# A change to a kernel

A Trainium2 kernel in raw Bass. Each change is traced through the code before it is run; then its result is given, and at the end why.

## The inputs

From the reference program:

~~~python
D_MODEL = 1024
BATCH = 1
SEQ = 512
DEPTH = 2
CHUNK = 64
N_A_LAYERS = DEPTH // 2
N_B_LAYERS = DEPTH - N_A_LAYERS
A_HEADS = 8
A_KEY_DIM = 128
A_VAL_DIM = D_MODEL // A_HEADS
A_FORGET_DIM = A_HEADS * A_KEY_DIM
A_IN_DIM = 2 * A_FORGET_DIM + 2 * D_MODEL
B_HEADS = 16
B_HEAD_DIM = D_MODEL // B_HEADS
B_DIM = B_HEADS * B_HEAD_DIM
B_PAST_CHUNKS = 8
B_BAND = (B_PAST_CHUNKS + 1) * CHUNK
REL_CLIP = 256
N_REL = REL_CLIP + CHUNK
FFN_DIM = -(-8 * D_MODEL // (3 * 256)) * 256
NORM_EPS = 1e-6
N_MOD = 6
MASK_VALUE = -1e30
MIN_FORGET = 1e-30
DEPTH_2 = 1
D_INNER = D_MODEL
M_WIDTH = D_INNER // 2
M_HEADS = 4
M_HEAD_DIM = M_WIDTH // M_HEADS
H_WIDTH = D_INNER - M_WIDTH
H_GROUPS = 8
HYENA_ORDER = 2
N_DIR = 2
CHUNK_2 = 128
FILTER_EMB = 33
FILTER_HIDDEN = 64
N_SIN = 3
DECAY_TARGET = 1e-2
FAST_DECAY_PCT = 0.3
SLOW_DECAY_PCT = 1.5
D_FF = 4 * D_MODEL
N_GATE = 2 * N_DIR * M_HEADS
EPS = 1e-6
OFF_MQ = 0
OFF_MK = OFF_MQ + M_WIDTH
OFF_HV = OFF_MK + M_WIDTH
def setup_inputs(seed=0):
    out = dict(first_inputs(seed))
    for name, value in second_inputs(seed + 1).items():
        if name != "x":
            out[name + "_2"] = value
    return out
def setup_inputs(seed=0):
    import zlib
    import numpy as np
    out = dict(_drawn_inputs(seed))
    spreads = {}
    factors = {'norm_mix': 6.774,
     'norm_ffn': 4.657,
     'a_out_norm': 7.838,
     'kv_norm': 8.0,
     'b_rel_bias': 2.927}
    for name, (base, spread) in spreads.items():
        noise = np.random.default_rng([zlib.crc32(name.encode()), seed]).standard_normal(out[name].shape)
        drawn = base * np.exp(spread * noise) if base else spread * noise
        out[name] = __import__('jax').numpy.asarray(drawn.astype(out[name].dtype))
    for name, factor in factors.items():
        out[name] = (out[name] * factor).astype(out[name].dtype)
    return out
~~~

## The kernel

This version passes the check below. Parts that the changes do not touch are left out, as marked.

~~~python
import itertools
import math
from contextlib import ExitStack
import concourse.bass as bass
from concourse import mybir
F32 = mybir.dt.float32
F32R = mybir.dt.float32r
I8 = mybir.dt.int8
ALU = mybir.AluOpType
ACT = mybir.ActivationFunctionType
AX = mybir.AxisListType
P = 128
SEQ = 512
D = 1024
KC = D // P
TB = SEQ // P
SLOT = 2048
A_HEADS = 8
# ... lines 19 to 23 left out
M_HEADS = 4
# ... lines 25 to 137 left out
def plan_outputs():
    first, ready, frees, used = {}, [], [], {}
    places, before, last = [], [], {}
    count = {"act": 0, "dve": 0}
    events = [0]
    def out(label, n, who, share=1, slots=(), banks=None):
        first.setdefault(label, len(ready))
        for i in range(n):
            if i % share == 0:
                count[who] += 1
            frees.append((who, count[who]))
            places.append(banks[i % len(banks)] if banks else len(places) % 4)
            before.append(last.get(places[-1]))
            last[places[-1]] = len(places) - 1
            events[0] += 1
            ready.append(events[0])
            if slots and (i + 1) % (n // len(slots)) == 0:
                used[W_AT[slots[(i + 1) // (n // len(slots)) - 1]]] = events[0]
# ... lines 156 to 163 left out
    for label, i in A_SLOTS:
# ... lines 165 to 171 left out
        else:
            out(f"v{i // 2}", 4, "act", slots=[(label, i)])
    out("wo0", 8, "dve", slots=[("wo0", i) for i in range(4)])
    def ffn(layer):
        for g in range(FFN_G + 1):
            if g < FFN_G:
                for i in (2 * g, 2 * g + 1):
                    out(f"fi{layer}_{i}", 2, "dve", 2, [(f"fi{layer}", i)])
            if g:
                out(f"fo{layer}_{g - 1}", 8, "dve", 1, [(f"fo{layer}", g - 1)])
    ffn("0")
    out("kk", 8, "act", slots=[("kk", i) for i in range(4)])
    for i in (0, 1):
        part(("vv", 2 * i))
        out(f"vv{i}", 4, "act", slots=[("vv", 2 * i + 1)])
    out("qq", 8, "act", slots=[("qq", i) for i in range(4)], banks=(0, 1))
    out("wo1", 8, "dve", slots=[("wo1", i) for i in range(4)], banks=(0, 1, 2, 3))
    ffn("1")
    out("mgate", 1, "dve", slots=[("mgate", 0)], banks=(5,))
# ... lines 191 to 197 stand in the diff
            out(f"fa{o}_{f}", 1, "act", slots=[("dft", 4 * o)] if f == 3 else ())
            out(f"fb{o}_{f}", 1, "dve", slots=[("dft", 4 * o + 1)] if f == 3 else ())
        part(("dft", 4 * o + 2))
        out(f"iy{o}", 4, "dve", slots=[("dft", 4 * o + 3)])
    out("wo2", 8, "dve", slots=[("wo2", i) for i in range(4)])
    for g in range(MLP_G + 1):
        if g < MLP_G:
# ... lines 205 to 208 left out
FIRST, READY, FREES, USED, PLACE, BEFORE = plan_outputs()
# ... lines 210 to 216 left out
U_SPEC, U_MIX0, U_YA, U_FFN0, U_KV, U_MIX1, U_O, U_FFN1, U_PRE2 = 0, 8, 16, 24, 32, 40, 48, 52, 60
# ... lines 218 to 226 left out
def build(nc, A, stop=None):
    hi_ring, raw_ring = 2, 3
    ctx = ExitStack()
    with ctx:
        def sb(name, shape, dt=F32):
            return ctx.enter_context(nc.sbuf_tensor(name, shape, dt))
        def sem(name):
            return ctx.enter_context(nc.semaphore(name))
        bank = [ctx.enter_context(nc.psum_tensor(f"bank{i}", [P, SEQ], F32)) for i in range(8)]
# ... lines 236 to 238 left out
        u_hi = sb("u_hi", [P, KC, SEQ], F32R)
        u_lo = sb("u_lo", [P, KC, SEQ], F32R)
# ... lines 241 to 248 left out
        zcol = sb("zcol", [P, 2])
        onec = sb("onec", [P, 1])
        ident = sb("ident", [P, P])
        ones = sb("ones", [P, P])
        lbt = sb("lbt", [P, 7, KC])
        rt = sb("rt", [P, 16])
        rc = sb("rc", [P, 16])
# ... lines 256 to 258 left out
        scr = sb("scr", [P, 8, SEQ])
        sq = [scr[:, 0, :], scr[:, 1, :]]
# ... lines 261 to 322 left out
        m_h = m_qk[:, 0:M_HEADS, :]
        m_v = view(ar(TB * HW), TB, HW)
        m_og = view(ar(M_HEADS * SEQ), M_HEADS, SEQ)
        m_w = view(ar(4 * 1280), 4, 1280)
        m_tri = view(ar(2 * P), 2, P)
        m_sel = view(ar(M_HEADS * P), M_HEADS, P)
        cv = view(ar(2 * SEQ), 2, SEQ)
        m_cc = ar(32)
        m_em = ar(32)
        m_rd = ar(16)
        m_dd = ar(16)
        g_all = cv[:, 1, :]
        cx = view(macc[:, :, :].rearrange("p a b -> p (a b)")[:, 0:2 * SEQ], 2, SEQ)
        R12 = macc[:, :, :].rearrange("p a b -> p (a b)")[:, 2 * SEQ:3 * SEQ]
        gi = scr[:, 0:2, :]
        gf = scr[:, 2:4, :]
# ... lines 339 to 344 stand in the diff
        h_tok = [view(ar(TB * HW), TB, HW) for _ in range(3)]
        h_A = view(ar(TB * HW), TB, HW)
        h_kA = view(ar(2 * HW), 2, HW)
        h_kB = view(ar(2 * HW), 2, HW)
        h_r = ar(32)
        h_m = ar(32)
        h_t = scr[:, 0:6, :]
        h_y = h_tok[0]
        spec_dram = nc.dram_tensor("spectra", (2, 2, TB, P, HW), F32).ap()
        raw_in = [sem(f"raw_in{i}") for i in range(raw_ring)]
        hi_done, lo_done = sem("hi_done"), sem("lo_done")
        m_hooked, m_pooled, m_step = sem("m_hooked"), sem("m_pooled"), sem("m_step")
        mod_sum, mod_col, acol_done = sem("mod_sum"), sem("mod_col"), sem("acol_done")
        product = sem("product")
        free = {"act": sem("out_free_act"), "dve": sem("out_free_dve")}
        gfree = {"act": sem("gram_free_act"), "dve": sem("gram_free_dve")}
        gram_ready = sem("gram_ready")
        vec_in, filt_in, x_in, mask_in, rel_in0, rel_in1, m_in = (
            sem(x) for x in ("vec_in", "filt_in", "x_in", "mask_in", "rel_in0", "rel_in1", "m_in"))
        rel_in = [rel_in0, rel_in1]
        rel_ready, mask_ready, taps_in = sem("rel_ready"), sem("mask_ready"), sem("taps_in")
        const_ready = sem("const_ready")
        cact_ready, lb_d, lb_e, lb_ready = sem("cact_ready"), sem("lb_d"), sem("lb_e"), sem("lb_ready")
        h_upd, sq_done, sq_add = sem("h_upd"), sem("sq_done"), sem("sq_add")
        n_col, n_root, n_diag, n_bc = (sem(x) for x in ("n_col", "n_root", "n_diag", "n_bc"))
        u_t, u_h, u_l = sem("u_t"), sem("u_h"), sem("u_l")
        g_h, g_l = sem("g_h"), sem("g_l")
        vlink, plink = sem("vlink"), sem("plink")
        f_red, f_sin, tap_done = sem("f_red"), sem("f_sin"), sem("tap_done")
        spec_ev = sem("spec_ev")
        spec_out = [sem("spec_out0"), sem("spec_out1")]
        a_keys, a_qf, a_lvl, a_os, a_yd, a_gated = (sem(x) for x in ("a_keys", "a_qf", "a_lvl", "a_os", "a_yd", "a_gated"))
        sg_done = sem("sg_done")
        at_s, at_sc, at_mx, at_e, at_p, at_tr, at_pt, at_v = (
            sem(x) for x in ("at_s", "at_sc", "at_mx", "at_e", "at_p", "at_tr", "at_pt", "at_v"))
        cv_y, cv_q, tr_done, tr_ev = (sem(x) for x in ("cv_y", "cv_q", "tr_done", "tr_ev"))
        ml_sum = sem("ml_sum")
        mg_q, mg_e, mg_l, mg_rows, mg_tr, mg_cc, mg_em = (
            sem(x) for x in ("mg_q", "mg_e", "mg_l", "mg_rows", "mg_tr", "mg_cc", "mg_em"))
# ... lines 384 to 389 stand in the diff
            sem(x) for x in ("hy_y", "hy_sq", "hy_rs", "hy_rt", "hy_n", "hy_tr", "hy_yf"))
        out_done = sem("out_done")
        p_col, p_mean, p_sq = (sem(x) for x in ("p_col", "p_mean", "p_sq"))
        fg_ready, p2_q, p2_rt, p2_rep, cv_d, og_done, mg_b = (
            sem(x) for x in ("fg_ready", "p2_q", "p2_rt", "p2_rep", "cv_d", "og_done", "mg_b"))
        block = ctx.enter_context(nc.Block())
        def vcol(name, i=0):
            return vec[:, VEC[name][0] + i:VEC[name][0] + i + 1]
# ... lines 398 to 403 left out
        def free_of(n):
            who, value = FREES[n]
            return free[who], value
# ... lines 407 to 437 left out
        def _(sp):
# ... lines 439 to 467 left out
        def _(pl):
            links = [0]
            def link(ins):
                ins.then_inc(plink, 1)
                links[0] += 1
                pl.wait_ge(plink, links[0])
# ... lines 474 to 520 left out
            for h in range(M_HEADS):
# ... lines 522 to 524 left out
                for d in range(2):
                    blocks = [m_w[:, 2 * (h % 2) + d, m_off[d][i]:] for i in range(TB)]
                    total = m_sum[:, d, :]
                    if d == 0:
# ... lines 529 to 531 left out
                        ins = pl.tensor_tensor(total[:, 3 * P:SEQ], total[:, 3 * P:SEQ], blocks[3][:, 0:P], ALU.add)
                    else:
# ... lines 534 to 536 left out
                        ins = pl.tensor_tensor(total[:, 0:P], total[:, 0:P], blocks[0][:, 0:P], ALU.add)
# ... lines 538 to 548 left out
        def _(pe):
            events = [0]
            def three(out, lh, ll, rh, rl, start, stop):
                pe.matmul(out, lh, rh, start=start, stop=False, skip_group_check=True)
                pe.matmul(out, lh, rl, start=False, stop=False, skip_group_check=True)
                return pe.matmul(out, ll, rh, start=False, stop=stop, skip_group_check=True)
            def complete(mm, n=None, slot=None):
                mm.then_inc(product, 1)
                events[0] += 1
                assert n is None or READY[n] == events[0], (n, READY[n], events[0])
                assert slot is None or USED[slot] == events[0], (slot, USED[slot], events[0])
            def claim(n):
                if BEFORE[n] is not None:
                    pe.wait_ge(*free_of(BEFORE[n]))
                return bank[PLACE[n]]
            def weights(label, i):
                w = W_AT[(label, i)]
                pe.wait_ge(lo_done, w + 1)
                return w, w_hi[w % hi_ring], w_lo[w % hi_ring]
# ... lines 568 to 593 left out
            def slot_std(label, i, first, count, nout=2, hook=None):
                w, hi, lo = weights(label, i)
                banks = [claim(first + j) for j in range(nout)]
                for k in range(KC):
                    wait_u(count + k + 1)
                    for j in range(nout):
                        c = k * 256 + j * P
                        mm = three(banks[j][:, :], hi[:, c:c + P], lo[:, c:c + P], u_hi[:, k, :], u_lo[:, k, :],
                                   k == 0, k == KC - 1)
                        if k == KC - 1:
                            complete(mm, first + j, w if j == nout - 1 else None)
                    if hook:
                        hook(k)
                mods(w)
            def slot_tok(label, i, first, count, hook=None):
                w, hi, lo = weights(label, i)
# ... lines 610 to 624 left out
            def slot_four(label, i, first, hi_src, lo_src, ready, start=True, stop=True):
                w, hi, lo = weights(label, i)
# ... lines 627 to 640 left out
            def slot_out(label, g, first, gcount):
                w, hi, lo = weights(label, g)
# ... lines 643 to 651 left out
            def mlp_slot(g):
                w, hi, lo = weights("mi", g)
                banks = [claim(FIRST[f"mi{g}"] + j) for j in range(2)]
# ... lines 655 to 692 left out
            for o in (0, 1):
# ... lines 694 to 713 left out
                w, hi, lo = weights("spec", 2 * o + 1)
# ... lines 715 to 813 left out
            def query_steps(i):
                w, hi, lo = weights("qq", i)
                banks = [claim(FIRST["qq"] + 2 * i + j) for j in range(2)]
# ... lines 817 to 825 left out
            def out_steps(i):
                w, hi, lo = weights("wo1", i)
                banks = [claim(FIRST["wo1"] + 2 * i + j) for j in range(2)]
# ... lines 829 to 837 left out
            def scores(g, j):
                if j == 0:
                    pe.wait_ge(*free_of(FIRST["qq"] + g))
# ... lines 841 to 870 left out
            pe.wait_ge(*free_of(FIRST["vv1"] + 3))
            queries = [query_steps(i) for i in range(1, 4)]
            outs = [out_steps(i) for i in range(4)]
            fill = {}
# ... lines 875 to 902 left out
            def two_norms(k):
# ... lines 904 to 911 left out
                if k == 4:
                    pe.wait_ge(n_diag, NORM["final"] + 1)
                    pe.matmul(bank[6][:, :], ones[:, :], diag[:, :, :], start=True, stop=True)
                    pe.matmul(bank[7][:, :], ones[:, :], diag2[:, :, :], start=True, stop=True).then_inc(n_bc, 1)
            slot_std("mgate", 0, FIRST["mgate"], U_PRE2, nout=1)
            for i in range(4):
                slot_std("mqk", i, FIRST["mqk"] + 2 * i, U_PRE2, hook=two_norms if i == 1 else None)
            pe.wait_ge(p2_rep, 1)
            pe.wait_ge(mg_rows, 1)
            for what in range(2):
                for d in range(2):
                    for j in range(TB):
                        c = (what * 8 + d * TB + j) * M_HEADS
                        rows = (gs if what == 0 else gt)[0:M_HEADS, d, j * P:(j + 1) * P]
                        mm = pe.transpose(bank[7][:, c:c + M_HEADS], rows, ident[0:M_HEADS, 0:M_HEADS])
# ... lines 927 to 947 stand in the diff
                    if n >= 2:
# ... lines 949 to 956 stand in the diff
                for d in range(2):
                    order = range(TB) if d == 0 else range(TB - 1, -1, -1)
                    for i in order:
                        a, z = (i * P, SEQ) if d == 0 else (0, (i + 1) * P)
                        o = m_off[d][i]
                        mm = pe.matmul(bank[4 + d][:, a:z], m_v[:, i, h * P:(h + 1) * P], m_w[:, 2 * (h % 2) + d, o:o + z - a],
                                       start=(i == order[0]), stop=(i == order[-1]), skip_group_check=True)
                    mm.then_inc(ml_num, 1)
                if h:
                    pe.wait_ge(ml_h, h)
                for d in range(2):
                    pe.wait_ge(ml_sum, 2 * h + d + 1)
                    for j in range(TB):
# ... lines 970 to 1007 stand in the diff
                    for name, w, hi, lo in (("fa", wa, hi_a, lo_a), ("fb", wb, hi_b, lo_b)):
                        n = FIRST[f"{name}{o}_{f}"]
                        b = claim(n)
                        for k in range(4):
                            pe.wait_ge(g_l, G_Z[o] + k + 1)
                            c = k * 512 + f * P
                            mm = three(b[:, :], hi[:, c:c + P], lo[:, c:c + P], g_hi[:, k, :], g_lo[:, k, :], k == 0, k == 3)
                        complete(mm, n, w if f == 3 else None)
                slot_four("dft", 4 * o + 2, FIRST[f"iy{o}"], u_hi[:, 0:4, :], u_lo[:, 0:4, :],
                          lambda k, o=o: (u_l, U_Y[o] + 2 * k + 1), stop=False)
                slot_four("dft", 4 * o + 3, FIRST[f"iy{o}"], u_hi[:, 4:8, :], u_lo[:, 4:8, :],
# ... lines 1019 to 1059 left out
        def _(act):
# ... lines 1061 to 1070 left out
            def ahead(label, i):
                feed(W_AT[(label, i)] + hi_ring - 1)
# ... lines 1073 to 1077 left out
            def squares(name, src, chunks=range(KC)):
                for c in chunks:
# ... lines 1080 to 1082 left out
                    act.activation(sq[c % 2], src[:, c, :], ACT.Square).then_inc(sq_done, 1)
            def root(n):
                act.wait_ge(n_col, n + 1)
                scale = 1.0 / P if 1 <= n <= A_HEADS else 1.0 / D
                act.activation(rt[:, 0:TB], bank[6][:, 0:TB], ACT.Sqrt, bias=zcol[:, 1:2], scale=scale).then_inc(n_root, 1)
            def upper_u(name, count, shift, reuse, between=None):
                fp = FROM_NORM[name]
                for c in range(KC):
                    act.wait_ge(u_t, fp + c + 1)
                    act.wait_ge(product, reuse(c))
                    act.activation(u_hi[:, c, :], tn[c % 4], ACT.Identity, bias=shift(c)).then_inc(u_h, 1)
# ... lines 1094 to 1108 left out
            for o in (0, 1):
# ... lines 1110 to 1125 left out
                def spectrum(f):
# ... lines 1127 to 1135 left out
                    else:
# ... lines 1137 to 1139 left out
                        src, scale = (b[0:1, :], 1.0 / (2 * SEQ)) if f == 0 else (spec_ny[0:1, :], 1.0)
# ... lines 1141 to 1262 left out
            def upper_o(g):
# ... lines 1264 to 1266 left out
                else:
                    act.wait_ge(product, used("qq", 3))
                    act.activation(u_hi[:, g, :], bank[6 + g % 2][:, :], ACT.Copy).then_inc(u_h, 1)
# ... lines 1270 to 1296 left out
            for c in range(KC):
                act.wait_ge(*finished("final", c))
                act.activation(u_hi[:, c, :], H[:, c, :], ACT.Identity, bias=zcol[:, 0:1], scale=fg[:, 0, c:c + 1]).then_inc(u_h, 1)
# ... lines 1300 to 1305 left out
            act.activation(rt[:, TB:2 * TB], rc[:, 3 * TB:4 * TB], ACT.Sqrt, bias=zcol[:, 1:2], scale=1.0 / D).then_inc(p2_rt, 1)
# ... lines 1307 to 1309 left out
            def middle_tap(n, c, count):
                act.wait_ge(*free_of(n))
                act.activation(cv[:, count % 2, :], cx[:, count % 2, :], ACT.Identity, bias=vcol("conv_b", c),
                               scale=vcol("conv_w", 20 + c)).then_inc(cv_y, 1)
            def query_key(c):
                act.wait_ge(cv_d, c + 1)
                act.activation(m_qk[:, c, :], cv[:, c % 2, :], ACT.Silu).then_inc(cv_q, 1)
            act.wait_ge(*free_of(FIRST["mgate"]))
            act.activation(g_all, g_all, ACT.Identity, bias=vcol("b_gates")).then_inc(mg_b, 1)
            ahead("mqk", 2)
            act.wait_ge(mg_q, 1)
            act.activation(gt[0:M_HEADS], gt[0:M_HEADS], ACT.Exp, scale=-1.0).then_inc(mg_e, 1)
            act.wait_ge(mg_e, 1)
            act.activation(gt[0:M_HEADS], gt[0:M_HEADS], ACT.Ln, bias=onec[0:M_HEADS, 0:1]).then_inc(mg_l, 1)
# ... lines 1324 to 1328 left out
                    middle_tap(FIRST["mqk"] + c, c, c)
                for c in (2 * i, 2 * i + 1):
                    query_key(c)
            for i in range(2):
                ahead("mv", i)
            act.wait_ge(mg_tr, 1)
            act.wait_ge(mg_cc, 1)
# ... lines 1336 to 1346 stand in the diff
                    w = m_w[:, 2 * (h % 2) + d, :]
                    act.activation(w, w, ACT.Exp, scale=-1.0).then_inc(ml_w, 1)
            weights_of(0)
            for h in range(M_HEADS):
                for d in range(2):
                    act.wait_ge(ml_num, 2 * h + d + 1)
                    if h:
                        act.wait_ge(ml_h, h)
# ... lines 1355 to 1367 stand in the diff
                act.activation(h_tok[c // 4][:, :, (c % 4) * P:(c % 4 + 1) * P], b, ACT.Copy).then_inc(tr_ev, 1)
            for i in range(6):
                ahead("h2", i)
                for c in (2 * i, 2 * i + 1):
                    if c >= 2:
                        act.wait_ge(tr_done, c - 1)
# ... lines 1374 to 1379 stand in the diff
                for k in range(4):
                    if o == 0:
                        act.wait_ge(tr_ev, 4)
                    else:
                        act.wait_ge(*free_of(FIRST["iy0"] + k))
                        act.wait_ge(product, used("dft", 1))
                    act.activation(g_hi[:, k, :], h_tok[o][:, k, :], ACT.Copy).then_inc(g_h, 1)
                ahead("dft", 4 * o)
                for f in range(5):
                    if f < 4:
                        if o:
                            act.wait_ge(hy_y, 4)
                        evacuate(FIRST[f"fa{o}_{f}"], h_A[:, f, :])
                        if f == 3:
                            ahead("dft", 4 * o + 1)
                    if f:
                        e = f - 1
                        act.wait_ge(hy_y, 4 * o + e + 1)
                        act.wait_ge(product, used("h2", 5) if o == 0 else used("dft", 3))
                        for x in (0, 1):
                            act.activation(u_hi[:, 4 * x + e, :], h_t[:, 2 + 2 * (e % 2) + x, :], ACT.Copy).then_inc(u_h, 1)
# ... lines 1401 to 1404 left out
            for h in range(M_HEADS):
                act.activation(u_hi[:, h, :], m_h[:, h, :], ACT.Copy).then_inc(u_h, 1)
            ahead("dft", 7)
            for j in range(TB):
                act.wait_ge(*free_of(FIRST["iy1"] + j))
                if j >= 2:
                    act.wait_ge(hy_rs, j - 1)
                act.activation(sq[j % 2], h_tok[2][:, j, :], ACT.Square).then_inc(hy_sq, 1)
            act.wait_ge(hy_rs, TB)
            act.activation(h_r, h_m, ACT.Sqrt, bias=zcol[:, 1:2], scale=1.0 / 64).then_inc(hy_rt, 1)
            for c in range(4):
                act.wait_ge(hy_tr, c + 1)
                act.wait_ge(u_l, U_MIX2 + 4 + max(c - 1, 0))
                act.activation(uf[c % 2], bank[4 + c % 2][:, :], ACT.Identity, bias=zcol[:, 0:1],
                               scale=vcol("hyena_norm", c)).then_inc(hy_yf, 1)
                act.wait_ge(hy_yf, c + 1)
                act.wait_ge(product, used("dft", 7))
                act.activation(u_hi[:, 4 + c, :], uf[c % 2], ACT.Copy).then_inc(u_h, 1)
# ... lines 1423 to 1427 left out
            for c in range(KC):
                act.wait_ge(h_upd, 8 + c + 1)
                act.wait_ge(product, used("wo2", 3))
                act.activation(u_hi[:, c, :], H[:, c, :], ACT.Identity, bias=zcol[:, 0:1],
                               scale=vcol("mlp_pre2", c)).then_inc(u_h, 1)
            for g in range(MLP_G + 1):
# ... lines 1434 to 1437 left out
                if g < MLP_G:
                    for i in (2 * g, 2 * g + 1):
                        n = FIRST[f"mi{g}"] + i % 2
                        if i >= 2:
                            act.wait_ge(*free_of(FIRST[f"mi{g - 1}"] + i % 2))
# ... lines 1443 to 1445 left out
                if g < MLP_G:
                    for i in (2 * g, 2 * g + 1):
                        n = FIRST[f"mi{g}"] + i % 2
                        act.wait_ge(*free_of(n))
# ... lines 1450 to 1454 left out
            act.activation(rt[:, 0:TB], bank[6][:, 0:TB], ACT.Sqrt, bias=zcol[:, 0:1], scale=1.0 / D).then_inc(n_root, 1)
        @block.vector
        def _(dve):
            links = [0]
            def link(ins):
                ins.then_inc(vlink, 1)
                links[0] += 1
                dve.wait_ge(vlink, links[0])
            fed = [0]
            def take_mods(point):
                sums, vectors = MOD_POINTS[point]
                dve.wait_ge(mod_sum, sums)
                for e in range(MOD_POINTS[point - 1][1] if point else 0, vectors):
                    b0 = VEC["mod_b0"][0] + e * KC
                    dve.tensor_tensor(modc[:, e * KC:(e + 1) * KC], bank[7][:, e * KC:(e + 1) * KC], vec[:, b0:b0 + KC],
                                      ALU.add).then_inc(mod_col, 1)
# ... lines 1471 to 1483 left out
            def ahead(label, i):
                feed(W_AT[(label, i)] + hi_ring - 1)
# ... lines 1486 to 1511 left out
            def on_diagonal(dst, col):
                return dve.tensor_tensor(dst, ident[:, :].unsqueeze(1).broadcast_to((P, TB, P)),
                                         col.unsqueeze(2).broadcast_to((P, TB, P)), ALU.mult)
# ... lines 1515 to 1520 left out
            def normalised(name, n, count, gain, shift=None):
# ... lines 1522 to 1524 left out
                def lower(c):
                    dve.wait_ge(u_h, count + c + 1)
                    hi = u_hi[:, c, :].bitcast(F32)
                    if shift is None:
                        ins = dve.tensor_tensor(u_lo[:, c, :], tn[c % 4], hi, ALU.subtract)
                    else:
                        ins = dve.scalar_tensor_tensor(u_lo[:, c, :], tn[c % 4], mcol(shift, c), hi, ALU.add, ALU.subtract)
# ... lines 1532 to 1549 left out
            def sum_mod(m, k):
# ... lines 1551 to 1558 left out
                else:
                    dve.wait_ge(m_step, (KC - 1) * M_STEPPED.index(m) + k)
                    ins = dve.scalar_tensor_tensor(acc, src[:, k * 256:(k + 1) * 256], cact[:, k:k + 1], acc, ALU.mult, ALU.add)
# ... lines 1562 to 1673 left out
            for idx, (label, i) in enumerate(A_SLOTS):
# ... lines 1675 to 1686 left out
                if label == "g0":
                    gates = 2 * i + 2
# ... lines 1689 to 1792 left out
            def lower_final(c):
                if c == 0:
                    dve.wait_ge(fg_ready, 2)
                dve.wait_ge(u_h, U_PRE2 + c + 1)
                dve.scalar_tensor_tensor(u_lo[:, c, :], H[:, c, :], fg[:, 0, c:c + 1], u_hi[:, c, :].bitcast(F32),
                                         ALU.mult, ALU.subtract).then_inc(u_l, 1)
            def add_both(c):
                k = MAIN["final"]
                dve.wait_ge(sq_done, 8 * k + c + 1)
                if c == 0:
                    dve.wait_ge(n_col, NORM["final"])
                    dve.tensor_copy(ssum, sq[0])
                    dve.tensor_scalar(ssum2, sq[0], fg[:, 1, 0:1], None, ALU.mult).then_inc(sq_add, 1)
                else:
                    dve.wait_ge(sq_add, 8 * k + c)
                    dve.tensor_tensor(ssum, ssum, sq[c % 2], ALU.add)
                    dve.scalar_tensor_tensor(ssum2, sq[c % 2], fg[:, 1, c:c + 1], ssum2, ALU.mult, ALU.add).then_inc(sq_add, 1)
# ... lines 1810 to 1823 left out
            dve.tensor_tensor(rc[:, 3 * TB:4 * TB], bank[6][:, TB:2 * TB], rc[:, 2 * TB:3 * TB], ALU.mult).then_inc(p2_q, 1)
# ... lines 1825 to 1829 left out
            on_diagonal(diag2, r12[:, :]).then_inc(n_diag, 1)
            ahead("mqk", 1)
            dve.wait_ge(p2_rep, 1)
            def scaled_out(n, dst):
                dve.tensor_tensor(dst, read(n)[:, :], R12, ALU.mult).then_inc(free["dve"], 1)
            def scaled_conv(n, count):
                if count >= 2:
                    dve.wait_ge(cv_d, count - 1)
                scaled_out(n, cx[:, count % 2, :])
            def outer_taps(n, c, count):
                y, x = cv[:, count % 2, :], cx[:, count % 2, :]
                w = VEC["conv_w"][0]
                dve.wait_ge(*free_of(n))
                dve.wait_ge(cv_y, count + 1)
                link(dve.scalar_tensor_tensor(y[:, 1:SEQ], x[:, 0:SEQ - 1], vec[:, w + c:w + c + 1], y[:, 1:SEQ], ALU.mult, ALU.add))
                dve.scalar_tensor_tensor(y[:, 0:SEQ - 1], x[:, 1:SEQ], vec[:, w + 40 + c:w + 40 + c + 1], y[:, 0:SEQ - 1],
                                         ALU.mult, ALU.add).then_inc(cv_d, 1)
# ... lines 1847 to 1859 left out
            for i in range(4):
# ... lines 1861 to 1868 left out
                if i == 0:
                    dve.wait_ge(mg_l, 1)
                    link(dve.scalar_tensor_tensor(r_f, r_f, 0.0, r_t, ALU.min, ALU.subtract))
                    for d in range(2):
                        ins = dve.tensor_tensor_scan(order(r_t, d), order(r_f, d), order(r_f, d), 0.0, ALU.add, ALU.bypass)
                    link(ins)
                    link(dve.tensor_tensor(r_s, r_i, r_t, ALU.subtract))
                    for d in range(2):
                        ins = dve.tensor_tensor_scan(order(r_i, d), order(r_s, d), order(r_s, d), 0.0, ALU.max, ALU.max)
                    link(ins)
                    dve.tensor_tensor(r_t, r_t, r_i, ALU.add).then_inc(mg_rows, 1)
            for i in range(2):
# ... lines 1881 to 1890 stand in the diff
                if h >= 2:
                    dve.wait_ge(ml_den, h - 1)
                for d in range(2):
                    dve.wait_ge(ml_mb, 2 * h + d + 1)
                    for i in range(TB):
# ... lines 1896 to 1902 stand in the diff
            for h in range(M_HEADS):
                dve.wait_ge(ml_m, 2 * h + 2)
                for i in range(TB):
                    dve.wait_ge(ml_s, 4 * h + i + 1)
                    for d in range(2):
                        a, z = (i * P, SEQ) if d == 0 else (0, (i + 1) * P)
                        w = m_w[:, 2 * (h % 2) + d, m_off[d][i]:m_off[d][i] + z - a]
                        dve.scalar_tensor_tensor(w, bank[2 + i % 2][:, a:z], P ** -0.5, w, ALU.mult, ALU.mult).then_inc(ml_p, 1)
                if h + 1 < M_HEADS:
                    exponents(h + 1)
                dve.wait_ge(ml_den, h + 1)
                link(dve.tensor_tensor(m_dd[:, 0:8], bank[6][:, 0:8], em[:, :, h], ALU.max))
                link(dve.scalar_tensor_tensor(m_dd[:, 0:8], bank[6][:, 0:8], -1.0, m_dd[:, 0:8], ALU.mult, ALU.max))
                link(dve.reciprocal(m_rd[:, 0:8], m_dd[:, 0:8]))
                for d in range(2):
                    on_diagonal(gs[:, d, :].rearrange("p (a b) -> p a b", a=TB), m_rd[:, d * TB:(d + 1) * TB]).then_inc(ml_rd, 1)
                dve.wait_ge(ml_nev, 2 * h + 2)
# ... lines 1920 to 1943 stand in the diff
                ahead("dft", 4 * o)
                def lower_product(f, o=o):
                    lower_u(U_Y[o] + 2 * f, f, h_t[:, 2 + 2 * (f % 2), :])
                    lower_u(U_Y[o] + 2 * f + 1, 4 + f, h_t[:, 3 + 2 * (f % 2), :])
                for f in range(4):
                    e = 4 * o + f
                    if f == 3:
# ... lines 1951 to 1954 left out
                    dve.wait_ge(*free_of(FIRST[f"fa{o}_{f}"]))
                    b = read(FIRST[f"fb{o}_{f}"])
                    za, ka, kb = h_A[:, f, :], h_kA[:, f % 2, :], h_kB[:, f % 2, :]
                    aa, bb, ab, ba = h_t[:, 0, :], h_t[:, 1, :], scr[:, 6, :], scr[:, 7, :]
# ... lines 1959 to 1963 left out
                    dve.wait_ge(*free_of(FIRST[f"fb{o}_{f}"]))
                    dve.tensor_tensor(yc, aa, bb, ALU.subtract)
                    ins = dve.tensor_tensor(ys, ab, ba, ALU.add)
                    if f == 0:
                        link(ins)
                        dve.tensor_copy(yc[0:1, :], aa[0:1, :])
                        ins = dve.tensor_copy(ys[0:1, :], bb[0:1, :])
                    ins.then_inc(hy_y, 1)
# ... lines 1972 to 1983 left out
            for j in range(TB):
                dve.wait_ge(hy_sq, j + 1)
                dve.tensor_reduce(groups[:, j, :], sq[j % 2].rearrange("p (g e) -> p g e", g=8), AX.X, ALU.add).then_inc(hy_rs, 1)
# ... lines 1987 to 2000 left out
            def add_normalised(name, gain, before, after=None):
                dve.wait_ge(n_bc, NORM[name] + 1)
                for c in range(KC):
                    ins = dve.scalar_tensor_tensor(tn[c % 2], Facc[:, c, :], vcol(gain, c), bank[6][:, :], ALU.mult, ALU.mult)
# ... lines 2005 to 2007 left out
                    dve.tensor_tensor(H[:, c, :], H[:, c, :], tn[c % 2], ALU.add).then_inc(h_upd, 1)
# ... lines 2009 to 2071 left out
def pack(inputs):
# ... lines 2073 to 2097 left out
    gates = np.zeros((P, 1), np.float32)
    gates[gate_rows, 0] = f["b_gates_2"]
# ... lines 2100 to 2195 left out
~~~

## The check

Each version is built for the chip and then run in the instruction-level simulator with its race detector on. The run must end, and the outputs must be finite and agree with the reference within bounds. A version can fail by a data race, a semaphore race, a deadlock, NaN or inf, wrong values, a read of memory that it has not written, or a refusal by the build. The simulator fills memory that was never written with NaN and refuses most reads of bytes that still belong to an earlier tile.

## Change 1, to the kernel above

~~~diff
--- before.py
+++ after.py
@@ -191,7 +191,7 @@
     out("mqk", 8, "dve", slots=[("mqk", i) for i in range(4)], banks=(0, 1, 2, 3, 4))
     part(("mv", 0))
     out("mv", 4, "act", slots=[("mv", 1)])
-    out("mo", 4, "dve", slots=[("mo", 0), ("mo", 1)])
+    out("mo", 4, "dve", slots=[("mo", 0), ("mo", 1)], banks=(1,))
     out("h2", 12, "dve", slots=[("h2", i) for i in range(6)])
     for o in (0, 1):
         for f in range(4):
@@ -339,6 +339,7 @@
         gt = scr[:, 4:6, :]
         gs = scr[:, 6:8, :]
         m_sum = scr[:, 4:6, :]
+        m_sq = [scr[:, x, :] for x in (0, 1, 4, 5)]
         m_dg = [scr[:, x, :].rearrange("p (a b) -> p a b", a=TB) for x in (2, 3, 6, 7)]
         m_off = [[0, 512, 896, 1152], [0, 128, 384, 768]]
         ar = Arena(M_HEADS * SEQ)
@@ -384,6 +385,7 @@
         ml_mb, ml_a, ml_w, ml_m, ml_s, ml_p, ml_num, ml_nev, ml_den, ml_rd, ml_bc, ml_h, ml_sq, ml_bf = (
             sem(x) for x in ("ml_mb", "ml_a", "ml_w", "ml_m", "ml_s", "ml_p", "ml_num", "ml_nev", "ml_den", "ml_rd",
                              "ml_bc", "ml_h", "ml_sq", "ml_bf"))
+        ml_g = sem("ml_g")
         ml_col, ml_root, ml_diag, ml_nbc, ml_y = (sem(x) for x in ("ml_col", "ml_root", "ml_diag", "ml_nbc", "ml_y"))
         sp_in = [sem("sp_in0"), sem("sp_in1")]
         hy_y, hy_sq, hy_rs, hy_rt, hy_n, hy_tr, hy_yf = (
@@ -927,21 +929,33 @@
             mm.then_inc(mg_tr, 1)
             for i in range(2):
                 slot_tok("mv", i, FIRST["mv"], U_PRE2)
-            for i in range(2):
-                slot_std("mo", i, FIRST["mo"] + 2 * i, U_PRE2)
             pe.wait_ge(m_in, 32)
             pe.wait_ge(mg_cc, 2)
             pe.wait_ge(free["act"], FREES[FIRST["mv"] + 3][1])
             pe.wait_ge(cv_q, 8)
             pe.wait_ge(h_upd, KC)
-            pe.wait_ge(*free_of(FIRST["mo"] + 3))
-            def bounds(h):
-                for d in range(2):
-                    if h:
-                        pe.wait_ge(ml_a, 2 * h)
-                    pe.matmul(bank[d][:, :], m_sel[0:M_HEADS, h, :], gi[0:M_HEADS, d, :],
-                              start=True, stop=True).then_inc(ml_mb, 1)
-            bounds(0)
+            def gate_steps():
+                for h in range(M_HEADS):
+                    w, hi, lo = weights("mo", h // 2)
+                    b = claim(FIRST["mo"] + h)
+                    for k in range(KC):
+                        c = k * 256 + (h % 2) * P
+                        mm = three(b[:, :], hi[:, c:c + P], lo[:, c:c + P], u_hi[:, k, :], u_lo[:, k, :], k == 0, k == KC - 1)
+                        if k == KC - 1:
+                            complete(mm, FIRST["mo"] + h, w if h % 2 else None)
+                        yield
+            gates = gate_steps()
+            def fill(count):
+                for _ in range(count):
+                    next(gates)
+            def bound(h, d):
+                if 2 * h + d:
+                    pe.wait_ge(ml_a, 2 * h + d)
+                pe.matmul(bank[0][:, :], m_sel[0:M_HEADS, h, :], gi[0:M_HEADS, d, :],
+                          start=True, stop=True).then_inc(ml_mb, 1)
+            bound(0, 0)
+            fill(1)
+            bound(0, 1)
             for h in range(M_HEADS):
                 for i in range(TB):
                     n = 4 * h + i
@@ -949,8 +963,12 @@
                         pe.wait_ge(ml_p, 2 * (n - 1))
                     pe.matmul(bank[2 + i % 2][:, :], m_qk[:, 4 + h, i * P:(i + 1) * P], m_qk[:, h, :],
                               start=True, stop=True).then_inc(ml_s, 1)
+                    if i:
+                        fill(1)
                 if h + 1 < M_HEADS:
-                    bounds(h + 1)
+                    bound(h + 1, 0)
+                    fill(1)
+                    bound(h + 1, 1)
                 pe.wait_ge(ml_p, 8 * (h + 1))
                 if h:
                     pe.wait_ge(ml_nev, 2 * h)
@@ -970,38 +988,38 @@
                         mm = pe.matmul(bank[6][:, d * TB + j:d * TB + j + 1], m_sum[:, d, j * P:(j + 1) * P], onec[:, :],
                                        start=True, stop=True)
                 mm.then_inc(ml_den, 1)
+                fill((3, 4, 4, 5)[h])
                 for d in range(2):
                     pe.wait_ge(ml_rd, 2 * h + d + 1)
                     pe.matmul(bank[6 + d][:, :], ones[:, :], gs[:, d, :], start=True, stop=True).then_inc(ml_bc, 1)
-            pe.wait_ge(ml_h, M_HEADS)
-            for h in range(M_HEADS):
-                pe.wait_ge(ml_sq, h + 1)
+            assert next(gates, None) is None
+            def turn_conv(c):
+                pe.wait_ge(cv_d, 8 + c + 1)
+                if c >= 2:
+                    pe.wait_ge(tr_ev, c - 1)
                 for j in range(TB):
-                    mm = pe.matmul(bank[7][:, h * TB + j:h * TB + j + 1], sq[h % 2][:, j * P:(j + 1) * P], onec[:, :],
-                                   start=True, stop=True)
-                mm.then_inc(ml_col, 1)
+                    mm = pe.transpose(bank[4 + c % 2][:, j * P:(j + 1) * P], cv[:, c % 2, j * P:(j + 1) * P], ident[:, :])
+                mm.then_inc(tr_done, 1)
             for i in range(6):
                 slot_std("h2", i, FIRST["h2"] + 2 * i, U_PRE2)
                 if i == 0:
                     for h in range(M_HEADS):
+                        pe.wait_ge(ml_sq, h + 1)
+                        for j in range(TB):
+                            mm = pe.matmul(bank[7][:, h * TB + j:h * TB + j + 1], m_sq[h][:, j * P:(j + 1) * P], onec[:, :],
+                                           start=True, stop=True)
+                        mm.then_inc(ml_col, 1)
+                if i in (1, 2):
+                    for h in (2 * i - 2, 2 * i - 1):
                         pe.wait_ge(ml_diag, h + 1)
-                        pe.matmul(bank[4 + h][:, :], ones[:, :], m_dg[h], start=True, stop=True).then_inc(ml_nbc, 1)
-                for c in (2 * i - 2, 2 * i - 1):
-                    if c >= 0:
-                        pe.wait_ge(cv_d, 8 + c + 1)
-                        if c >= 2:
-                            pe.wait_ge(tr_ev, c - 1)
-                        elif c == 0:
-                            pe.wait_ge(ml_y, 4)
-                        for j in range(TB):
-                            mm = pe.transpose(bank[4 + c % 2][:, j * P:(j + 1) * P], cv[:, c % 2, j * P:(j + 1) * P], ident[:, :])
-                        mm.then_inc(tr_done, 1)
-            for c in (10, 11):
-                pe.wait_ge(cv_d, 8 + c + 1)
-                pe.wait_ge(tr_ev, c - 1)
-                for j in range(TB):
-                    mm = pe.transpose(bank[4 + c % 2][:, j * P:(j + 1) * P], cv[:, c % 2, j * P:(j + 1) * P], ident[:, :])
-                mm.then_inc(tr_done, 1)
+                        if h >= 2:
+                            pe.wait_ge(ml_y, h - 1)
+                        pe.matmul(bank[6 + h % 2][:, :], ones[:, :], m_dg[h], start=True, stop=True).then_inc(ml_nbc, 1)
+                if i:
+                    turn_conv(2 * i - 2)
+                    turn_conv(2 * i - 1)
+            turn_conv(10)
+            turn_conv(11)
             for o in (0, 1):
                 (wa, hi_a, lo_a), (wb, hi_b, lo_b) = weights("dft", 4 * o), weights("dft", 4 * o + 1)
                 for f in range(4):
@@ -1336,11 +1354,7 @@
             act.activation(m_em, bank[7][:, 32:64], ACT.Exp, scale=-1.0).then_inc(mg_cc, 1)
             for j in range(TB):
                 evacuate(FIRST["mv"] + j, m_v[:, j, :], ACT.Identity, bias=zcol[:, 0:1], scale=r12[:, j:j + 1])
-            for i in range(2):
-                ahead("mo", i)
-                for j in (2 * i, 2 * i + 1):
-                    act.wait_ge(*free_of(FIRST["mo"] + j))
-                    act.activation(m_og[:, j, :], m_og[:, j, :], ACT.Sigmoid).then_inc(og_done, 1)
+            ahead("mo", 0)
             def weights_of(h):
                 for d in range(2):
                     act.wait_ge(ml_a, 2 * h + d + 1)
@@ -1355,13 +1369,15 @@
                     act.activation(scr[:, 2 + d, :], bank[4 + d][:, :], ACT.Copy).then_inc(ml_nev, 1)
                 if h + 1 < M_HEADS:
                     weights_of(h + 1)
-            act.wait_ge(ml_h, M_HEADS)
+                if h == 1:
+                    ahead("mo", 1)
+            ahead("h2", 0)
             for h in range(M_HEADS):
-                if h >= 2:
-                    act.wait_ge(ml_col, h - 1)
-                act.activation(sq[h % 2], m_h[:, h, :], ACT.Square).then_inc(ml_sq, 1)
-            act.wait_ge(ml_col, M_HEADS)
-            act.activation(rt[:, :], bank[7][:, 0:16], ACT.Sqrt, bias=zcol[:, 1:2], scale=1.0 / P).then_inc(ml_root, 1)
+                act.wait_ge(*free_of(FIRST["mo"] + h))
+                act.activation(m_og[:, h, :], m_og[:, h, :], ACT.Sigmoid).then_inc(og_done, 1)
+            for h in range(M_HEADS):
+                act.wait_ge(ml_g, h + 1)
+                act.activation(m_sq[h], m_h[:, h, :], ACT.Square).then_inc(ml_sq, 1)
             def turned(c):
                 act.wait_ge(tr_done, c + 1)
                 b = bank[4 + c % 2][:, :].rearrange("p (j f) -> p j f", j=TB)
@@ -1374,6 +1390,9 @@
                     middle_tap(FIRST["h2"] + c, 8 + c, 8 + c)
                     if c >= 2:
                         turned(c - 2)
+                if i == 0:
+                    act.wait_ge(ml_col, M_HEADS)
+                    act.activation(rt[:, :], bank[7][:, 0:16], ACT.Sqrt, bias=zcol[:, 1:2], scale=1.0 / P).then_inc(ml_root, 1)
             turned(10)
             turned(11)
             for o in (0, 1):
@@ -1881,10 +1900,7 @@
                 ahead("mv", i)
             dve.wait_ge(mg_tr, 1)
             dve.tensor_copy(m_cc, bank[7][:, 0:32]).then_inc(mg_cc, 1)
-            for i in range(2):
-                ahead("mo", i)
-                for j in (2 * i, 2 * i + 1):
-                    scaled_out(FIRST["mo"] + j, m_og[:, j, :])
+            ahead("mo", 0)
             dve.wait_ge(mg_cc, 2)
             em = m_em.rearrange("p (x h) -> p x h", h=M_HEADS)
             def exponents(h):
@@ -1896,7 +1912,7 @@
                         a, z = (i * P, SEQ) if d == 0 else (0, (i + 1) * P)
                         o = m_off[d][i]
                         x = (d * TB + i) * M_HEADS + h
-                        ins = dve.tensor_scalar(m_w[:, 2 * (h % 2) + d, o:o + z - a], bank[d][:, a:z], m_cc[:, x:x + 1], 0.0,
+                        ins = dve.tensor_scalar(m_w[:, 2 * (h % 2) + d, o:o + z - a], bank[0][:, a:z], m_cc[:, x:x + 1], 0.0,
                                                 ALU.subtract, ALU.max)
                     ins.then_inc(ml_a, 1)
             exponents(0)
@@ -1920,24 +1936,32 @@
                 dve.wait_ge(ml_bc, 2 * h + 2)
                 dve.tensor_tensor(m_h[:, h, :], scr[:, 2, :], bank[6][:, :], ALU.mult)
                 link(dve.tensor_tensor(scr[:, 3, :], scr[:, 3, :], bank[7][:, :], ALU.mult))
-                link(dve.tensor_tensor(m_h[:, h, :], m_h[:, h, :], scr[:, 3, :], ALU.add))
-                dve.wait_ge(og_done, M_HEADS)
-                dve.tensor_tensor(m_h[:, h, :], m_h[:, h, :], m_og[:, h, :], ALU.mult).then_inc(ml_h, 1)
-            dve.wait_ge(ml_root, 1)
-            link(dve.reciprocal(rc[:, :], rt[:, :]))
+                dve.tensor_tensor(m_h[:, h, :], m_h[:, h, :], scr[:, 3, :], ALU.add).then_inc(ml_h, 1)
+                scaled_out(FIRST["mo"] + h, m_og[:, h, :])
+                if h == 1:
+                    ahead("mo", 1)
+            ahead("h2", 0)
+            dve.wait_ge(ml_h, M_HEADS)
             for h in range(M_HEADS):
-                on_diagonal(m_dg[h], rc[:, h * TB:(h + 1) * TB]).then_inc(ml_diag, 1)
-            ahead("h2", 0)
-            for h in range(M_HEADS):
-                dve.wait_ge(ml_nbc, h + 1)
-                dve.scalar_tensor_tensor(m_h[:, h, :], bank[4 + h][:, :], vcol("mlstm_norm", h), m_h[:, h, :],
-                                         ALU.mult, ALU.mult).then_inc(ml_y, 1)
+                dve.wait_ge(og_done, h + 1)
+                dve.tensor_tensor(m_h[:, h, :], m_h[:, h, :], m_og[:, h, :], ALU.mult).then_inc(ml_g, 1)
             for i in range(6):
                 ahead("h2", i)
                 for c in (2 * i, 2 * i + 1):
                     scaled_conv(FIRST["h2"] + c, 8 + c)
                 for c in (2 * i, 2 * i + 1):
                     outer_taps(FIRST["h2"] + c, 8 + c, 8 + c)
+                if i == 0:
+                    dve.wait_ge(ml_root, 1)
+                    link(dve.reciprocal(rc[:, :], rt[:, :]))
+                    for h in range(M_HEADS):
+                        on_diagonal(m_dg[h], rc[:, h * TB:(h + 1) * TB]).then_inc(ml_diag, 1)
+                if i in (1, 2):
+                    for h in (2 * i - 2, 2 * i - 1):
+                        dve.wait_ge(ml_nbc, h + 1)
+                        dve.wait_ge(ml_g, h + 1)
+                        dve.scalar_tensor_tensor(m_h[:, h, :], bank[6 + h % 2][:, :], vcol("mlstm_norm", h), m_h[:, h, :],
+                                                 ALU.mult, ALU.mult).then_inc(ml_y, 1)
             for o in (0, 1):
                 for k in range(4):
                     lower_g(G_Z[o] + k, h_tok[o][:, k, :])
~~~

### Trace

**Step 1, hunks in order.**
- Plan: the four `mo` outputs all go to bank 1.
- `m_sq` names scr slices 0, 1, 4 and 5.
- New semaphore `ml_g`.
- PE: the two `mo` slots become generator `gate_steps`, advanced by `fill`. `bounds` becomes `bound`, which uses bank 0 only.
- PE scores: one `fill(1)` after i = 1, 2, 3, and one between the two bounds.
- PE tail: `fill((3,4,4,5)[h])`. Column sums move after h2 slot 0, broadcasts to banks 6/7 at i = 1, 2, and `turn_conv` takes the transposes.
- ACT: sigmoids move after the head loop, squares go to `m_sq`, and the root moves to i = 0.
- DVE: `scaled_out` of `mo` goes inside the head loop, the gate product goes after it, and the norm work goes inside h2.

**Step 2, does the generator run exactly dry?** It yields 4 × 8 = 32 times.
- Head 0: 1 + 3 + 1 + 3 = 8.
- Heads 1 and 2: 3 + 1 + 4 = 8 each.
- Head 3: 3 + 5 = 8.

The total is 32, so `assert next(gates, None) is None` holds. Each `mo` product completes before its head's `ml_bc` matmuls. The earlier `fill = {}` is in the same function, but its printed place precedes the new `def fill`, so the rebinding comes later. Product order stays mv, mo, h2, and `w if h % 2 else None` matches two outputs per slot, so the READY and USED assertions agree. `slot_std` also ran `mods(w)`, which the generator omits. Its body is left out, so whether it does anything at these slots is not visible.

**Step 3, bank 1.** `claim(FIRST["mo"] + h)` for h = 0 waits for the previous holder (mqk or mv), and for h = 1..3 for the DVE free of `mo` h−1. That free comes from `scaled_out(FIRST["mo"] + h, ...)` at the end of DVE head h.

Could this lock? In head 1 PE claims at i = 1. DVE's end of head 0 needs `ml_bc` 2, `ml_nev` 2 and product mo0, and PE issued what these need before head 1. `exponents(1)`, earlier in DVE head 0, needs `bound(1,0)` and `bound(1,1)`, both issued in PE head 0. There is no cycle. Head 3 claims `mo` 3 after DVE finishes head 2, by the same pattern. The DVE free order mqk, mo, h2 matches the plan.

**Step 4, bank 0 with one bound at a time.** `bound(h, d)` waits `ml_a >= 2h+d`. For (0,1) that is 1, the first exponent's reads. For (1,0) it is 2, and for (3,1) it is 7. DVE raises `ml_a` on the last of four reads per d, so every overwrite follows the reads. DVE waits `ml_mb >= 2h+d+1` before reading.

First use: bank 0's mqk readers are covered by `pe.wait_ge(cv_q, 8)` and mv's ACT reader by the wait on free act. Dropping the `mo`+3 wait loses nothing, since `mo` no longer uses banks 0, 2 or 3. The same two waits cover the first scores in banks 2/3.

**Step 5, weight feeding.** The ring holds two slots.
- `ahead("mo", 0)` feeds mo1 after mv1 has been consumed; PE consumed mv before the heads.
- `ahead("mo", 1)` feeds h2 slot 0 over mo0, which is used up at the end of `fill(4)` in head 1. ACT issues this after `weights_of(2)`, which needs `ml_a` 6. DVE supplies that before its wait for `ml_den` 2. PE reaches the fill without further ACT work, so nothing closes a loop.
- `ahead("h2", 0)` after both loops needs mo1, complete after head 3's `fill(5)`.

ACT runs its `ahead("h2", 0)` before sigmoids and squares, and DVE's waits at the matching place. `feed` itself is left out, but its call points keep a workable order.

**Step 6, the earlier `ml_h`.** It now fires on the add, before gating. PE's `ml_h, h` protects bank 6, and the bank 6 and 7 reads precede the add, with `link` between. ACT's `ml_h, h` protects scr 2/3, which DVE has finished reading. The gate product waits `ml_h` 4 and `og_done` h+1. Sigmoid h waits for the `mo` h free, which `scaled_out` raises. So `m_og` is written, transformed and read in order. `scaled_out` takes bank 1 and R12 in SBUF into SBUF, so it has one PSUM input and is legal.

**Step 7, does `m_sq` overwrite live bytes?** Slices 0 and 1 are `gi`, read last by `bound(3,1)`. DVE waited `ml_mb` 8, then raises `ml_g`, and ACT squares after `ml_g`. Slices 4 and 5 are `m_sum`, read last by the matmuls raising `ml_den` 4, which DVE waited for. Slices 2, 3, 6 and 7 for `m_dg` are numerators DVE has consumed and `gs`, whose broadcast reads end at `ml_bc` 8. The later `h_t` writes follow `ml_root` and `ml_nbc` 4 on DVE, so PE's reads are over.

**Step 8, banks 4 to 7 in the tail, with `pe.wait_ge(ml_h, M_HEADS)` and the `ml_y` 4 wait removed.** Column sums enter bank 7 after `ml_sq` 1. That follows `ml_g` 1, which follows DVE's wait on `ml_h` 4, so head 3's reads of banks 6/7 are done. ACT's root reads bank 7 after `ml_col` 4. PE writes bank 7 for h = 1 only after `ml_diag` 2, which follows `ml_root`. For h = 2, 3 the waits are `ml_y` 1 and 2, exactly the readers of banks 6 and 7.

`turn_conv(0)` and `(1)` write banks 4/5 with no explicit `ml_nev` wait. They wait `cv_d` 9 and 10, which DVE raises after waiting `ml_nev` 8, so ACT's copies have completed. From c = 2, `tr_ev >= c-1` covers the alternation.

**Step 9, the h2 loop for deadlock.**
- PE i = 0: slot, then `ml_sq` waits. ACT's squares precede its taps, and DVE's `ml_g` precedes h2.
- ACT i = 0: taps 0, 1, then `ml_col`, root. DVE i = 0: taps, root wait, diagonals.
- PE i = 1: `ml_diag` 1 and 2, broadcasts, turns 0 and 1.
- ACT c = 2 waits `tr_done` 1. DVE's `outer_taps(2)` waits for that tap. PE does not wait for `ml_y` here, so the chain moves.
- DVE then waits `ml_nbc` 1, 2 and raises `ml_y` 1, 2.
- PE i = 2 takes `ml_y` 1, 2, then turns 2 and 3. Later trips have only turns, and 10 and 11 follow the loop.

The normalisation of `m_h` follows ACT's squares through `ml_col`, `ml_root` and `ml_nbc`.

**Step 10, h2 claims.** Banks 0, 2 and 3 have mv as recorded holder. Their later bound and score readers are done by PE's waits on `ml_rd` 8 and `ml_p` 32. Bank 1 waits for `mo` 3's free.

**Step 11, weighing.** No fault follows from the printed lines. The riskiest new access is the unguarded-looking transpose into banks 4/5, closed by `pe.wait_ge(cv_d, 8 + c + 1)`. What remains is the hidden `mods` and `feed`. The forecast is a pass.

Verdict before the run: it passes the check (chance of passing: 84 in 100).

### Result

The version passed the check. It also gave the right result on a Trainium2 chip.

## Why change 1 passed

A near version failed with a data race:

~~~text
PsumBankConflict: PSUM bank conflict (core 0): DVE READ(bank1) and the earlier PE WRITE(bank1) both use PSUM bank 1, partitions 0-31, and nothing orders them: the earlier instruction is PE instruction #6443 and engine DVE is only synchronized with PE instructions through #6438.
Prior Instruction I-9574 :  PE Matmult out=[dt.float32@bank1_set:[[512, 128], [1, 512]]] in=[dt.float32r@u_hi_set+512:[[4096, 128], [1, 512]], dt.float32r@w_lo1_set+256:[[2048, 128], [1, 128]]] start_tensor_calc=False stop_tensor_calc=False tile_size=(128, 128) tile_position=(0, 0) 
[cut]
~~~

From that version to this one:

~~~diff
--- before.py
+++ after.py
@@ -1913,5 +1913,5 @@
                         o = m_off[d][i]
                         x = (d * TB + i) * M_HEADS + h
-                        ins = dve.tensor_scalar(m_w[:, 2 * (h % 2) + d, o:o + z - a], bank[d][:, a:z], m_cc[:, x:x + 1], 0.0,
+                        ins = dve.tensor_scalar(m_w[:, 2 * (h % 2) + d, o:o + z - a], bank[0][:, a:z], m_cc[:, x:x + 1], 0.0,
                                                 ALU.subtract, ALU.max)
                     ins.then_inc(ml_a, 1)
~~~

The place where it could most easily have broken is bank 1. PE now runs the gate products there during the heads, while the bounds that DVE reads sit in `bank[0]`. PE writes each bound with `pe.matmul(bank[0][:, :], m_sel[0:M_HEADS, h, :], gi[0:M_HEADS, d, :],`. DVE reads the same bank, `bank[0][:, a:z]`, after `ml_mb` reaches 2h+d+1, and `pe.wait_ge(ml_a, 2 * h + d)` holds the next overwrite until those reads finish.

The near version left that operand as `bank[d]`, so for d = 1 DVE read bank 1. The message names DVE READ(bank1) against PE instruction #6443, with DVE synchronized only through #6438. The operands `u_hi_set+512` and `w_lo1_set+256` fit the third matmul of `three` at k = 1 of a gate output. Likely this is head 0: after `bound(0, 1)` come two scores and three gate matmuls, five instructions, the distance from #6438 to #6443. The wait on `ml_mb` cannot cover those later writes. Bank 1 would not have held the bound either; its values were not run to comparison.

The rule comes from the Trainium skill's page on PSUM: two engines must not use one bank and quadrant at once. The message applies it. The chip run gave the right result.

The trace in hindsight. The forecast was right. Step 4 decided it: `bound(h, d)` waits for `ml_a` 2h+d, giving 1 for (0,1), 2 for (1,0) and 7 for (3,1), all of which recount. It did not quote the changed DVE operand, `bank[0][:, a:z]`, and step 1's DVE line leaves that change out, so the agreement of writer and reader bank was assumed. Step 3 treats bank 1 only for gate claims and frees. The 32 advances of step 2 recount as 8 per head. Step 2 on `mods` and step 5 on `feed` rested on left-out lines; the pass settles that neither breaks this version in the simulator, and the chip result was right too.

To carry over. When a change moves a product to another PSUM bank and gives the old bank to other matmuls, check that every reader of the product names the new bank, since a semaphore on the product does not order later writes to the old one.
